# A change to a kernel

A Trainium2 kernel in raw Bass. Each change is traced through the code before it is run; then its result is given, and at the end why.

## The inputs

From the reference program:

~~~python
D_MODEL = 1024
BATCH = 1
SEQ = 256
DEPTH = 2
HEAD_DIM = 64
ROPE_THETA = 500000.0
ROPE_FRAC = 4
EPS = 1e-6
Q_BLOCK = 128
A_WIDTH = D_MODEL // 2
A_GROUPS = 4
A_GDIM = A_WIDTH // A_GROUPS
A_CHUNK = 128
B_HEADS = 8
B_QK_DIM = 32
B_V_DIM = 2 * B_QK_DIM
B_WIDTH = B_HEADS * B_V_DIM
C_WIDTH = D_MODEL // 2
C_KERNEL = 31
D_HEADS = 8
D_KV_GROUPS = 2
D_WIDTH = D_HEADS * HEAD_DIM
CMP_BLOCK = 32
CMP_STRIDE = 16
CMP_HIDDEN = 2 * HEAD_DIM
SLC_BLOCK = 64
SLC_TOPK = 16
WINDOW = 512
MEM_TOKENS = 256
M_HEADS = 4
M_WIDTH = M_HEADS * HEAD_DIM
MIX_WIDTH = A_WIDTH + B_WIDTH + M_WIDTH
EVEN_SPLITS = (A_WIDTH, A_WIDTH, A_WIDTH,
               2 * B_HEADS * B_QK_DIM, 2 * B_HEADS * B_QK_DIM, B_WIDTH, B_WIDTH,
               M_WIDTH, M_WIDTH)
ODD_SPLITS = (C_WIDTH, C_WIDTH, C_WIDTH,
              D_WIDTH, 6 * D_KV_GROUPS * HEAD_DIM, 3 * D_HEADS, D_WIDTH,
              M_WIDTH, M_WIDTH)
EVEN_IN = sum(EVEN_SPLITS)
ODD_IN = sum(ODD_SPLITS)
D_RNN = D_MODEL
def setup_inputs(seed=0):
    out = dict(first_inputs(seed))
    for name, value in second_inputs(seed + 1).items():
        if name != "x":
            out[name + "_2"] = value
    return out
def setup_inputs(seed=0):
    import zlib
    import numpy as np
    out = dict(_drawn_inputs(seed))
    spreads = {}
    factors = {'mem_norm': 7.841,
     'l0_a_vnorm': 4.243,
     'l0_b_qnorm': 2.963,
     'l0_b_knorm': 2.703,
     'l0_b_lk1': 2.986,
     'l0_b_lq2': 8.0,
     'l0_b_subln': 3.196,
     'l0_m_qnorm': 8.0,
     'l0_m_knorm': 8.0,
     'l1_c_conv_b': 3.689,
     'l1_c_norm': 3.106,
     'l1_d_qnorm': 7.143,
     'l1_d_knorm': 7.319,
     'l1_d_cmp_pos_k': 8.0,
     'l1_d_cmp_pos_v': 8.0,
     'l1_m_qnorm': 8.0,
     'l1_m_knorm': 8.0,
     'norm_mix_g_2': 2.896,
     'norm_ffn_g_2': 3.319,
     'lru_ba_2': 8.0,
     'lru_bx_2': 5.959,
     'kv_ada_b_2': 6.417,
     'kv_norm_g_2': 8.0,
     'mla_kv_latent_g_2': 8.0,
     'mla_q_latent_g_2': 8.0,
     'final_g_2': 2.812}
    for name, (base, spread) in spreads.items():
        noise = np.random.default_rng([zlib.crc32(name.encode()), seed]).standard_normal(out[name].shape)
        drawn = base * np.exp(spread * noise) if base else spread * noise
        out[name] = __import__('jax').numpy.asarray(drawn.astype(out[name].dtype))
    for name, factor in factors.items():
        out[name] = (out[name] * factor).astype(out[name].dtype)
    return out
~~~

## The kernel

This version passes the check below. Parts that the changes do not touch are left out, as marked.

~~~python
import math
from contextlib import ExitStack
import numpy as np
import concourse.bass as bass
from concourse import mybir
F32 = mybir.dt.float32
F32R = mybir.dt.float32r
I32 = mybir.dt.int32
U32 = mybir.dt.uint32
ALU = mybir.AluOpType
ACT = mybir.ActivationFunctionType
AX = mybir.AxisListType
P = 128
S = 256
NT = S // P
D = 1024
# ... lines 17 to 20 left out
B_HEADS, B_DK, B_DV = 8, 32, 64
M_HEADS, HD = 4, 64
# ... lines 23 to 25 left out
CMP_BLOCK, CMP_STRIDE = 32, 16
# ... lines 27 to 33 left out
MLA_HEADS, QK_NOPE, QK_ROPE, V_HEAD = 16, 64, 32, 64
QK = QK_NOPE + QK_ROPE
Q_LORA, KV_LORA = 384, 256
# ... lines 37 to 43 left out
FUNCS = {"gelu_tanh": ACT.Gelu_apprx_tanh, "silu": ACT.Silu, "sigmoid": ACT.Sigmoid, "copy": ACT.Copy}
VECTORS = [("mem_norm", 8), ("l0_norm", 8), ("l1_norm", 8), ("l0_a_bs", 4), ("l1_c_conv_w", 124),
# ... lines 46 to 62 left out
        self.own, self.counts, self.eng = own, counts, None
    def on(self, eng):
        self.eng = eng
        return self
    def __call__(self, ins, sem=None, wait=True):
        sem = self.own if sem is None else sem
        ins.then_inc(sem, 1)
        n = self.counts.get(sem.num, 0) + 1
        self.counts[sem.num] = n
# ... lines 72 to 74 left out
def build(nc, I, out, upto=99):
    ctx = ExitStack()
    counts = {}
    lasting = lambda name: ctx.enter_context(nc.semaphore(name))
    of_stage, cleared = [], []
    def sem(name):
        of_stage.append(nc.alloc_semaphore(name))
        return of_stage[-1]
# ... lines 83 to 97 left out
    at = [BASE]
    def place(name, shape, dt=F32, size=None):
# ... lines 100 to 108 left out
    ident = place("ident", [P, P])
# ... lines 110 to 112 left out
    X = place("x_res", [P, NT, D])
# ... lines 114 to 116 left out
    at[0] = AUX
# ... lines 118 to 127 left out
    for name, rows in VECTORS:
# ... lines 129 to 144 left out
        def __call__(self, name, shape, dt=F32):
# ... lines 146 to 150 left out
    zone = Zone()
    bank_pair = nc.alloc_psum_tensor("bank_pair", [P, 2, 512], F32)
    banks = [bank_pair[:, i, :] for i in range(2)] + [nc.alloc_psum_tensor(f"bank{i}", [P, 512], F32) for i in range(2, 8)]
# ... lines 154 to 156 left out
    acc_ready = lasting("acc_ready")
    acc_free = {"a": lasting("acc_free_act"), "v": lasting("acc_free_dve")}
# ... lines 159 to 222 left out
    owners = []
    def acc_bank(g):
        return banks[g % 4]
    def wait_acc_free(pe, g):
        if g >= 4:
            o = owners[g - 4]
            pe.wait_ge(acc_free[o], owners[:g - 3].count(o))
    def load_small(eng, pairs):
        for dst, src in pairs:
# ... lines 232 to 240 left out
        for _ in range(n):
# ... lines 242 to 274 left out
    def project(name, lhs, evac, owner, K=KD, width=None, chunks=None, ahead=3, mod_steps=0,
                beside=None, norm_next=False):
# ... lines 277 to 285 left out
        owners.extend(owner(i, t) for i, _, _, _, t in todo)
        m0 = modulation.steps
        plan = mod_steps if type(mod_steps) is list else [mod_steps] * len(todo)
        before = lambda j: m0 + sum(plan[:max(j, 0)])
# ... lines 290 to 324 left out
    def project_split(name, src, evac, owner, K=KD, parts=None, mod_steps=0, norm_next=False):
# ... lines 326 to 332 left out
        owners.extend(owner(i, t) for i, t in todo)
# ... lines 334 to 416 left out
        zone.at = mark
    def project_rows(name, rows, order, evac, normed_at, gains=None, gated=False, ready=None, at_act=None, at_dve=None,
                     at_pe=None, mod_steps=(0, 0), plain=0):
        if not stage():
            return
        K = len(order)
# ... lines 423 to 574 left out
        zone.at = mark
# ... lines 576 to 582 left out
        owners.extend(owner(g) for g in range(groups))
# ... lines 584 to 622 left out
    def inverse_root(f, v, y, t, mean_done, root_done, eng, done=None):
# ... lines 624 to 641 left out
    def turned_rows(xn, jobs):
# ... lines 643 to 654 left out
        def on_dve(dve):
            for k in range(0, KD, 2):
                dve.wait_ge(tr_done, k + 1)
                got = banks[4 + k % 4][:, 0:S]
                for d, mult, add in jobs:
                    if add is None:
                        ins = nc.vector.tensor_scalar(d[:, k, :], got, mult[:, k:k + 1], None, ALU.mult)
                    else:
                        ins = nc.vector.tensor_scalar(d[:, k, :], got, mult[:, k:k + 1], add[:, k:k + 1], ALU.mult, ALU.add)
# ... lines 664 to 696 left out
    def transpose_all(pieces, loads=()):
# ... lines 698 to 701 left out
        freed = {"a": sem(f"tr{n}_free_act"), "v": sem(f"tr{n}_free_dve")}
        v0 = small[0] + 16 * len(loads)
        with StageBlock() as block:
# ... lines 705 to 717 left out
            def body(eng, who, get):
                f = get.on(eng)
                for i, (dst, src) in enumerate(pieces):
# ... lines 721 to 725 left out
                    for j, (d, lo, hi) in enumerate(parts):
                        if who == "a":
                            ins = nc.scalar.activation(d, banks[i % 8][lo:hi, 0:r], ACT.Copy)
                        else:
                            ins = nc.vector.tensor_copy(d, banks[i % 8][lo:hi, 0:r])
# ... lines 731 to 737 left out
    def group_norms(f, eng, ss, todo, mean_done, root_done, sq):
        p = todo[0][0].shape[0]
        at, c = [], 0
        for src, _, _, _ in todo:
# ... lines 742 to 744 left out
        for i in range(len(todo) + 2):
            if i < len(todo):
                src, _, _, d = todo[i]
# ... lines 748 to 771 left out
        for i in range(len(todo) + 1):
            now = None
            if i < len(todo):
                src, dst, _, d = todo[i]
# ... lines 776 to 778 left out
            if i >= 1:
                src, dst, gain, d = todo[i - 1]
# ... lines 781 to 792 left out
        before = None
# ... lines 794 to 817 left out
    def attention(units, score_banks=(0, 1, 6, 7), beside=None):
# ... lines 819 to 825 left out
        SB = len(s_bank)
# ... lines 827 to 833 left out
        with StageBlock() as block:
# ... lines 835 to 887 left out
            def _(dve):
                f = dve_f.on(dve)
                inverted = {}
                for i in range(N + 5):
                    if "dve" in also:
                        also["dve"](f, dve, i)
                    if i < N:
# ... lines 895 to 900 left out
                        if u["mask"] is None:
                            ins = nc.vector.tensor_scalar(s, s_bank[i % SB][:, 0:nk], u["scale"], None, ALU.mult)
                        else:
                            ins = nc.vector.scalar_tensor_tensor(s, s_bank[i % SB][:, 0:nk], u["scale"], u["mask"],
                                                                 ALU.mult, ALU.add)
                        f(ins, s_taken, wait=False)
                    if 1 <= i <= N:
                        m, u = i - 1, units[i - 1]
                        dve.wait_ge(s_taken, m + 1)
                        ins = nc.vector.tensor_reduce(st[:, m % 8, 0:1], s_sb[m % 4][:, 0:u["nk"]], AX.X, ALU.max, negate=True)
# ... lines 911 to 932 left out
                    if i >= 5:
# ... lines 934 to 938 left out
                        if u["add"]:
                            dve.wait_ge(out_done, j)
                            ins = nc.vector.scalar_tensor_tensor(u["out"], bank, inv, u["out"], ALU.mult, ALU.add)
                        else:
                            ins = nc.vector.tensor_scalar(u["out"], bank, inv, None, ALU.mult)
# ... lines 944 to 948 left out
        zone.at = mark
# ... lines 950 to 1006 left out
    def first_block():
# ... lines 1008 to 1030 left out
        with StageBlock() as block:
# ... lines 1032 to 1088 left out
            def _(act):
                f = act_f.on(act)
                def squares(who):
                    rows, loaded_rows, done, c, _ = jobs[who]
# ... lines 1093 to 1101 left out
                def scale(who):
                    rows, loaded_rows, done, c, _ = jobs[who]
# ... lines 1104 to 1107 left out
                def copy(who, k):
                    _, _, done, _, gain = jobs[who]
                    act.wait_ge(done["turned"], k + 1)
                    if who == "x":
                        act.wait_ge(src_low, KD)
                    f(nc.scalar.activation(HT[:, k, :], banks[4 + k % 4][:, 0:S], ACT.Copy, scale=gain[:, k:k + 1]),
                      done["copied_act"], wait=False)
# ... lines 1115 to 1150 left out
            def _(dve):
                f = dve_f.on(dve)
                v = nc.vector
                def mean(who):
                    rows, loaded_rows, done, c, _ = jobs[who]
# ... lines 1156 to 1162 left out
                def scale(who):
                    rows, loaded_rows, done, c, _ = jobs[who]
# ... lines 1165 to 1169 left out
                def copy(who, k):
                    _, _, done, _, gain = jobs[who]
                    dve.wait_ge(done["turned"], k + 1)
                    if who == "x":
                        dve.wait_ge(src_high, KD)
                        dve.wait_ge(src_low, KD)
                    f(v.tensor_scalar(HT[:, k, :], banks[4 + k % 4][:, 0:S], gain[:, k:k + 1], None, ALU.mult),
                      done["copied_dve"], wait=False)
# ... lines 1178 to 1226 left out
    def ranges_evac(dst, ranges, width):
        def evac(f, who, i, t, bank, free):
# ... lines 1229 to 1231 left out
            for j, (a, b, fn) in enumerate(parts):
                last = j == len(parts) - 1
                if who == "v":
                    ins = nc.vector.tensor_copy(dst[:, t, a:b], bank[:, a - c0:b - c0])
                else:
                    ins = nc.scalar.activation(dst[:, t, a:b], bank[:, a - c0:b - c0], FUNCS[fn])
# ... lines 1238 to 1254 left out
        def evac(f, who, i, t, bank, free, x_done=None):
# ... lines 1256 to 1264 left out
    zone.at = behind_rows
# ... lines 1266 to 1289 left out
    def even_input():
# ... lines 1291 to 1332 left out
        at = {}
        def dve_work(f, dve):
# ... lines 1335 to 1347 left out
            heads = mem_k.rearrange("p t (g d) -> p t g d", d=HD)
# ... lines 1349 to 1435 left out
        with StageBlock() as block:
# ... lines 1437 to 1444 left out
            def _(dve):
# ... lines 1446 to 1449 left out
                for q, (i, k) in enumerate(slices):
# ... lines 1451 to 1463 left out
                    while debt > 0:
# ... lines 1465 to 1472 left out
                        got = next(work, None)
# ... lines 1474 to 1648 left out
        zone.at = mark
# ... lines 1650 to 1661 left out
    def even_output():
        squared, mean_done, root_done, rows_b, rows_m = (
            sem(f"even_out_{x}") for x in ("squared", "mean", "root", "rows_b", "rows_memory"))
        heads = lambda a: a.rearrange("p t (h d) -> p t h d", d=B_DV)
# ... lines 1666 to 1690 left out
        zone.at = subln_end
# ... lines 1692 to 1696 left out
    zone.at = keep_first
# ... lines 1698 to 1720 left out
    CT = conv_tile("conv_in_t", [P, C_BLOCKS, PAD + S])
    CY = conv_tile("conv_out_t", [P, C_BLOCKS, S])
# ... lines 1723 to 1746 left out
    def odd_input():
# ... lines 1748 to 1764 left out
        turned_act, turned_dve, _, turn_ahead, turn_behind = turned_rows(odd_rows, [(HT, C("l1_norm", 0, 8), None)])
        flat = lambda a, w: P1[:, :, a:a + w]
        heads = lambda a, w: P1[:, :, a:a + w].rearrange("p t (g d) -> p t g d", d=HD)
        rows_of = [(1536, 512, dg[:, 0, :], 0, 0), (K_SLC, P, dg[:, 1, :], 1024, 16), (K_WIN, P, dg[:, 1, :], 1280, 20)]
        COLS0, COLS1, M_COL, C_COL = slice(0, 24), slice(24, 34), 24, 32
        with StageBlock() as block:
# ... lines 1771 to 1867 left out
            def _(act):
# ... lines 1869 to 1879 left out
                def squares(b, a, w, o, after):
                    act.wait_ge(acc_free["a"], evacuated(after))
# ... lines 1882 to 1898 left out
                act.wait_ge(acc_free["a"], evacuated(7))
# ... lines 1900 to 1916 left out
                for i in range(2):
                    act.wait_ge(acc_ready, gc + i + 1)
                    nc.scalar.activation(HID[:, i, :, :].rearrange("p g n -> p (g n)"), banks[6 + i][:, 0:D_GROUPS * N_CMP],
                                         ACT.Silu).then_inc(acc_free["a"], 1)
                act.wait_ge(acc_free["a"], hidden_done)
# ... lines 1922 to 1941 left out
                act.wait_ge(k_turned, 1)
# ... lines 1943 to 1954 left out
            def _(dve):
                f = dve_f.on(dve)
                v = nc.vector
                def ready():
                    dve.wait_ge(dve_order, counts[dve_order.num])
                def conv(lo, hi):
                    for k in range(lo, hi):
                        ready()
                        for b in range(C_BLOCKS):
                            w = C("l1_c_conv_w", C_BLOCKS * k + b)
                            if k == 0:
                                ins = v.tensor_scalar(CY[:, b, :], CT[:, b, 0:S], w, C("l1_c_conv_b", b), ALU.mult, ALU.add)
                            else:
                                ins = v.scalar_tensor_tensor(CY[:, b, :], CT[:, b, k:k + S], w, CY[:, b, :], ALU.mult, ALU.add)
                            f(ins, conv_done if k == C_KERNEL - 1 and b == C_BLOCKS - 1 else None, wait=False)
# ... lines 1970 to 1985 left out
                dve.wait_ge(acc_free["a"], evacuated(3))
# ... lines 1987 to 2015 left out
                for a, w, _, _, c in rows_of:
                    f(v.tensor_tensor(heads(a, w), heads(a, w), spread_cols(c, w // HD), ALU.mult), wait=False)
                ready()
                for a, w, gain, _, _ in rows_of:
                    f(v.tensor_tensor(heads(a, w), heads(a, w), spread_gain(gain, w // HD), ALU.mult), wait=False)
                ready()
                o, half = 768, 8
                turns = []
# ... lines 2024 to 2052 left out
                f(v.tensor_tensor(heads(M_Q, 256), heads(M_Q, 256), spread_cols(M_COL, 4), ALU.mult), wait=False)
                f(v.tensor_tensor(KC[:, :, :], KC[:, :, :], kc_inv, ALU.mult), wait=False)
                ready()
                f(v.tensor_tensor(heads(M_Q, 256), heads(M_Q, 256), spread_gain(mg[:, :], 4), ALU.mult), normed[1], wait=False)
# ... lines 2057 to 2084 left out
    zone.at = cmp_mark
# ... lines 2086 to 2096 left out
    cmp_scored, cmp_shifted, cmp_exped, cmp_weighed, cmp_turned, cmp_copied, cmp_out, cmp_stored = (
        sem(f"cmp_{x}") for x in ("scored", "shifted", "exped", "weighed", "turned", "copied", "out", "stored"))
# ... lines 2099 to 2210 left out
        zone.at = odd_mix_end
# ... lines 2212 to 2217 left out
    zone.at = WORK
# ... lines 2219 to 2246 left out
        zone.at = mark
    LP = CONV_WIDTH - 1
    RC = zone("rec_in_t", [P, KD, LP + S])
    GT = zone("gate_t", [P, KD, S])
    XC = zone("conv_t", [P, KD, S])
# ... lines 2252 to 2262 left out
    def lru_block():
# ... lines 2264 to 2269 left out
        at = {job: g0 + n for n, job in enumerate(order)}
# ... lines 2271 to 2282 left out
        turned_act, turned_dve, _, turn_ahead, turn_behind = turned_rows(lru_rows, [(HT, GM[:, 0, :], sh1)])
        with StageBlock() as block:
# ... lines 2285 to 2299 left out
            def _(pe):
                def wide_group(g, w, cols):
# ... lines 2302 to 2311 left out
                    last.then_inc(acc_ready, 1)
                for job in order:
# ... lines 2314 to 2319 left out
                    else:
# ... lines 2321 to 2329 left out
                        last.then_inc(acc_ready, 1)
# ... lines 2331 to 2336 left out
                for n, half in enumerate(halves):
                    for i in range(2):
                        w = slots[outs[i] % 3][:, 0:KD * 512].rearrange("p (k n) -> p k n", k=KD)
                        for t in range(NT):
# ... lines 2341 to 2348 left out
                            if n:
                                last.then_inc(acc_ready, 1)
                keep_streaming(banks[7], 8)
            @block.scalar
            def _(act):
                def freed(ins):
                    ins.then_inc(acc_free["a"], 1)
                    counts[acc_free["a"].num] = counts.get(acc_free["a"].num, 0) + 1
                def gelu(n):
                    g = at[("gel", n)]
                    act.wait_ge(acc_ready, g + 1)
                    freed(nc.scalar.activation(GT[:, 2 * n:2 * n + 2, :].rearrange("p a b -> p (a b)"), acc_bank(g)[:, :], ACT.Gelu))
                def sigmoids(n):
                    for kind, dst, name in (("r", R, "lru_ba_2"), ("i", IG, "lru_bx_2")):
                        g = at[(kind, n)]
                        act.wait_ge(acc_ready, g + 1)
                        for j in range(2):
                            ins = nc.scalar.activation(dst[:, 2 * n + j, :], acc_bank(g)[:, j * S:(j + 1) * S], ACT.Sigmoid,
# ... lines 2367 to 2379 left out
                for n in range(4):
                    g = at[("rec", n)]
                    act.wait_ge(acc_ready, g + 1)
# ... lines 2383 to 2403 left out
            def _(dve):
                f = dve_f.on(dve)
                v = nc.vector
                def conv(n):
                    dve.wait_ge(acc_free["a"], evacuated("rec", n))
                    for k in range(CONV_WIDTH):
                        for b in (2 * n, 2 * n + 1):
                            w = C("lru_conv_w_2", KD * k + b)
                            if k == 0:
                                ins = v.tensor_scalar(XC[:, b, :], RC[:, b, 0:S], w, C("lru_conv_b_2", b), ALU.mult, ALU.add)
                            else:
                                ins = v.scalar_tensor_tensor(XC[:, b, :], RC[:, b, k:k + S], w, XC[:, b, :], ALU.mult, ALU.add)
                            if k == CONV_WIDTH - 1:
                                ins.then_inc(conv_done, 1)
                            else:
                                f(ins, wait=(b == 2 * n + 1))
# ... lines 2420 to 2434 left out
                def decays(n):
                    for p in (2 * n, 2 * n + 1):
                        dve.wait_ge(acc_free["a"], evacuated("r", p))
                        for b in (2 * p, 2 * p + 1):
                            v.tensor_scalar(R[:, b, :], R[:, b, :], SPL[:, 0, b:b + 1], None, ALU.mult).then_inc(la_ready, 1)
                    dve.wait_ge(acc_free["a"], evacuated("i", 2 * n + 1))
# ... lines 2441 to 2447 left out
                def states(n):
# ... lines 2449 to 2454 left out
                    dve.wait_ge(acc_free["a"], evacuated("gel", 2 * n + 1))
# ... lines 2456 to 2490 left out
                for i in range(2):
                    for t in range(NT):
                        g = gout + 2 * i + t
                        xs, tmp = X[:, t, i * 512:(i + 1) * 512], TMP[:, 0:512]
                        dve.wait_ge(acc_ready, g + 1)
# ... lines 2496 to 2501 left out
    def peer(l, q_name, rows_in, jobs_in, gate_cols, normed_at=None, gains=None):
        zone.at = WORK
        zone.limit = WORK_END - SLOT
# ... lines 2505 to 2528 left out
        if stage():
# ... lines 2530 to 2539 left out
            with StageBlock() as block:
# ... lines 2541 to 2550 left out
                def _(pe):
                    def score(h):
# ... lines 2553 to 2555 left out
                        pe.wait_ge(acc_free["a"], owners[:g0 + g + 1].count("a"))
# ... lines 2557 to 2564 left out
                    for h in range(H):
# ... lines 2566 to 2579 left out
                        last.then_inc(acc_ready, 1)
# ... lines 2581 to 2590 left out
                def _(act):
# ... lines 2592 to 2599 left out
                    for h in range(H):
                        act.wait_ge(acc_ready, g0 + h + 1)
                        if h >= 2:
                            act.wait_ge(scored, h - 1)
                        f(nc.scalar.activation(QT[:, h % 2, :, :].rearrange("p a b -> p (a b)"),
                                               acc_bank(g0 + h)[:, :], ACT.Copy), acc_free["a"], wait=False)
# ... lines 2606 to 2627 left out
                def _(dve):
                    f = dve_f.on(dve)
                    v = nc.vector
                    rows = [(i, t) for i in range(2) for t in range(NT)]
# ... lines 2632 to 2766 left out
        def ring(name, shape, dt=F32):
# ... lines 2768 to 2791 left out
        if stage():
# ... lines 2793 to 2799 left out
            def at_least(eng, s, value):
                if type(value) is not int or value > 0:
                    eng.wait_ge(s, value)
# ... lines 2803 to 2805 left out
            with StageBlock() as block:
# ... lines 2807 to 2817 left out
                def _(dve):
                    def step(n, s):
                        at_least(dve, built, n - R4 + 1)
                        rows = row.unsqueeze(1)
# ... lines 2822 to 2874 left out
                def _(act):
# ... lines 2876 to 2889 left out
                    nc.scalar.activation(stats[:, 56 + l:57 + l], ident[:, 0:1], ACT.Gelu)
# ... lines 2891 to 2904 left out
        if stage():
# ... lines 2906 to 2911 left out
            if l == 0:
                tile_loaded = [sem(f"late_tile_loaded{i}") for i in range(4)]
                tile_used, row_ready = sem("late_tile_used"), sem("late_row_ready")
                TILES = nc.alloc_sbuf_tensor_at("late_tiles", [P, 4, D], F32, offset=WORK)
# ... lines 2916 to 2923 left out
            def end_tile(name, shape, dt=F32):
                t = nc.alloc_sbuf_tensor_at(f"{name}{l}", [P] + shape, dt, offset=end_at[0])
                end_at[0] += (int(np.prod(shape)) * 4 + 31) // 32 * 32
                return t
            DIAG, ONES, ROW = end_tile("gate_diag", [KD, P]), end_tile("gate_ones", [P]), end_tile("gate_columns", [D])
            GS, XN, FG = end_tile("gated_sum", [NT, 2, 512]), end_tile("final_rows", [NT, D]), end_tile("final_gain", [D])
# ... lines 2930 to 2944 left out
            def rows(b):
                return slice(b * P, (b + 1) * P) if type(b) is int else bass.ds(b * P, P)
            with StageBlock() as block:
                @block.sync
                def _(sp):
                    def step(b, k):
                        if type(b) is int and b < DEEP + 2:
                            at_least(sp, v_low, b - 3)
                            slot, done = v_slot(b, k)
                            sp.dma_start(slot, v_dram[rows(b), :]).then_inc(done, 16)
                        else:
# ... lines 2956 to 2959 left out
                            sp.dma_start(UR[:, k, :], u_dram[rows(b), :]).then_inc(u_loaded[k], 16)
                            sp.wait_ge(v_low, b - 1)
                            sp.dma_start(VR[:, k, :], v_dram[rows(b), :]).then_inc(v_loaded[k], 16)
# ... lines 2963 to 3110 left out
                def _(dve):
# ... lines 3112 to 3151 left out
                    def gate_columns():
# ... lines 3153 to 3156 left out
                        for half in range(2):
                            c = slice(4 * half, 4 * half + 4)
                            f(nc.vector.tensor_tensor(DIAG[:, c, :], ident[:, :].unsqueeze(1).broadcast_to([P, 4, P]),
# ... lines 3160 to 3186 left out
                    else:
                        f(nc.vector.tensor_scalar(stats[:, 0:NT], stats[:, 0:NT], 1.0 / D, EPS, ALU.mult, ALU.add), mean_done)
# ... lines 3189 to 3195 left out
        zone.at = WORK
        return XN
    zone.at = WORK
    HKV = zone("h_kv_t", [P, KD, S])
    latent_start = zone.at
    next_sh1, next_sc1, _, _, next_sc2, _ = mods(48)
# ... lines 3202 to 3204 left out
                               (4, MOD[:, 104:112], C("kv_norm_g_2", 0, 8))):
            f(nc.vector.scalar_tensor_tensor(GM[:, i, :], scale, 1.0, gain, ALU.add, ALU.mult), wait=False)
    latent_rows = peer(0, "peer_q0", peer_rows, [(HT, GM[:, 1, :], sh2)], g2, LATENT_ROWS_AT, latent_gains)
    assert modulation.steps == modulation.total or upto < 99
    sh1, sc1, g1, sh2, sc2, g2 = mods(48)
    zone.at = latent_start
    DKV = zone("latent_kv", [P, NT, 288])
# ... lines 3212 to 3218 stand in the diff
    lg = zone("latent_gains", [P, KV_LORA + Q_LORA])
    ss = zone("sums", [P, 3, 16])
    posi = zone("positions", [P, NT], I32)
    posri = zone("positions_row", [P, S], I32)
    posf = zone("positions_f", [P, NT])
    posrf = zone("positions_row_f", [P, S])
    frq = zone("freqs", [P, 16])
    ang = zone("angles", [P, 6, NT, 16])
    pmask = zone("pos_mask", [P, NT, S])
    load_early += [(lg[:, 0:KV_LORA], bcast(I["mla_kv_latent_g_2"])), (lg[:, KV_LORA:], bcast(I["mla_q_latent_g_2"][0])),
                   (posri[:, :], bcast(I["positions_2"][0])), (frq[:, :], bcast(I["freqs"]))]
    load_early += [(posi[:, t:t + 1], I["positions_2"][0, t * P:(t + 1) * P].rearrange("(p o) -> p o", o=1))
# ... lines 3231 to 3237 stand in the diff
        pd, pq, pkv, pu = (pn[x][0] for x in ("dkv", "dq", "ukv", "uq"))
# ... lines 3239 to 3264 stand in the diff
                issue_early(sp)
                for p in (pd, pq, pkv, pu):
                    load_panels(sp, p + 3)
            v0 = small[0]
            @block.tensor
            def _(pe):
                def rows(g, lhs, w, n):
                    wait_acc_free(pe, g)
                    K = w.shape[1]
                    for k in range(K):
                        if g == gd:
                            turn_ahead(pe, k)
                        last = nc.tensor.matmul(acc_bank(g)[:, 0:n], lhs(k), w[:, k, :], start=(k == 0), stop=(k == K - 1))
# ... lines 3278 to 3296 stand in the diff
                    rows(gd + t, lambda k: HKV[:, k, t * P:(t + 1) * P], wd, 288)
                wq = slots[pq % 3][:, 0:KD * Q_LORA].rearrange("p (k n) -> p k n", k=KD)
                wait_panel(pe, pq)
                for t in range(NT):
                    rows(gq + t, lambda k: HT[:, k, t * P:(t + 1) * P], wq, Q_LORA)
                pe.wait_ge(kv_normed, NT)
                for k in range(2):
                    for t in range(NT):
                        c = (2 * k + t) * P
                        last = nc.tensor.transpose(banks[4][:, c:c + P], DKV[:, t, k * P:(k + 1) * P], ident[:, :])
                last.then_inc(lt_turned, 1)
# ... lines 3308 to 3353 stand in the diff
                if len(dst.shape) == 3:
                    got = got.rearrange("p (a b) -> p a b", a=dst.shape[1])
                ins = nc.scalar.activation(dst, got, ACT.Copy) if who == "a" else nc.vector.tensor_copy(dst, got)
                ins.then_inc(acc_free[who], 1)
                counts[acc_free[who].num] += 1
            @block.scalar
            def _(act):
                turned_act(act)
                act.wait_ge(sin_in, 1)
                nc.scalar.activation(ang[:, 2:4, :, :].rearrange("p i t h -> p (i t h)"),
                                     ang[:, 0:2, :, :].rearrange("p i t h -> p (i t h)"), ACT.Sin).then_inc(sin_out, 1)
                rows_out(act, "a", gd, DKV[:, 0, :], 288)
                act.wait_ge(*freed(gd))
                nc.scalar.activation(sq[:, 0:KV_LORA], DKV[:, 0, 0:KV_LORA], ACT.Square, accum_out=ss[:, 0, 0:1]).then_inc(kv_squared, 1)
                act.wait_ge(kv_mean, 1)
                nc.scalar.activation(ss[:, 1, 0:2], ss[:, 0, 0:2], ACT.Sqrt).then_inc(kv_root, 1)
                rows_out(act, "a", gq, DQ[:, 0, :], Q_LORA)
                act.wait_ge(*freed(gq))
                act.wait_ge(kv_squared, 1)
                nc.scalar.activation(sq[:, 0:Q_LORA], DQ[:, 0, :], ACT.Square, accum_out=ss[:, 0, 2:3]).then_inc(q_squared, 1)
                act.wait_ge(lt_turned, 1)
# ... lines 3375 to 3397 stand in the diff
                v = nc.vector
                turned_dve(dve)
                def ready():
                    dve.wait_ge(dve_order, counts[dve_order.num])
                def norm(T, n, cols, gain, squares, mean, root, normed):
                    f(v.scalar_tensor_tensor(sq[:, 512:512 + n], T[:, 1, 0:n], 1.0, T[:, 1, 0:n], ALU.mult, ALU.mult,
                                             accum_out=ss[:, 0, cols.start + 1:cols.stop]))
# ... lines 3405 to 3407 left out
                    for t in range(NT):
                        c = cols.start + t
                        f(v.scalar_tensor_tensor(T[:, t, 0:n], T[:, t, 0:n], ss[:, 1, c:c + 1], gain, ALU.mult, ALU.mult), normed,
                          wait=False)
                def rope(x1, x2, shape, done):
                    cos, sin = (ang[:, i, :, :] if len(shape) == 3 else ang[:, i, :, :].unsqueeze(2).broadcast_to(shape)
                                for i in (3, 2))
                    n = int(np.prod(shape[1:]))
                    if len(shape) == 3:
                        view = lambda i: sq[:, i * n:(i + 1) * n].rearrange("p (t h) -> p t h", t=NT)
                    else:
                        view = lambda i: sq[:, i * n:(i + 1) * n].rearrange("p (t g h) -> p t g h", t=NT, h=16)
                    ready()
                    for i, (x, y) in enumerate(((x1, cos), (x2, sin), (x1, sin), (x2, cos))):
                        f(v.tensor_tensor(view(i), x, y, ALU.mult), wait=False)
                    ready()
                    f(v.tensor_tensor(x1, view(0), view(1), ALU.subtract), done, wait=False)
                    f(v.tensor_tensor(x2, view(2), view(3), ALU.add), done, wait=False)
                    dve.wait_ge(done, counts[done.num])
# ... lines 3427 to 3439 left out
                f(v.tensor_scalar(flat(1), flat(1), -1.0, math.pi / 2, ALU.mult, ALU.add), sin_in)
                rows_out(dve, "v", gd + 1, DKV[:, 1, :], 288)
                dve.wait_ge(*freed(gd + 1))
                norm(DKV, KV_LORA, slice(0, 2), lg[:, 0:KV_LORA], kv_squared, kv_mean, kv_root, kv_normed)
                rows_out(dve, "v", gq + 1, DQ[:, 1, :], Q_LORA)
                dve.wait_ge(*freed(gq + 1))
# ... lines 3446 to 3464 stand in the diff
                    v=[VN[:, k, h * V_HEAD:(h + 1) * V_HEAD] for k in range(NT)], scale=QK ** -0.5,
                    mask=pmask[:, t, :], coef=None, out=AO[:, t, h * V_HEAD:(h + 1) * V_HEAD], add=False, guard=False)
               for h in range(MLA_HEADS) for t in range(NT)])
    def latent_output():
        diag_ready, row_ready, row_stored = (sem(f"latent_out_{x}") for x in ("diag_ready", "row_ready", "row_stored"))
        v = nc.vector
        zone.at = WORK
# ... lines 3472 to 3474 left out
        def dve_diag(f, dve):
            f(v.memset(ones[:, :], 1.0), wait=False)
            f(v.tensor_tensor(diag[:, :, :], ident[:, :].unsqueeze(1).broadcast_to([P, KD, P]),
                              g1.unsqueeze(2).broadcast_to([P, KD, P]), ALU.mult), diag_ready)
        def pe_row(pe):
            pe.wait_ge(diag_ready, 1)
            pe.wait_ge(acc_free["v"], owners[:first_group[pn["mla_out"][0]]].count("v"))
            pe.wait_ge(acc_free["a"], owners[:first_group[pn["mla_out"][0]]].count("a"))
# ... lines 3483 to 3492 left out
        row_banks = [acc_bank(g + 2), acc_bank(g + 3)]
# ... lines 3494 to 3496 left out
    peer(1, "peer_q1", peer_rows, [(HT, GM[:, 3, :], sh2)], g2)
    ctx.close()
def expert_blocks(u):
    layers, experts, d = u.shape
    return u.reshape(layers, experts // P, P, d // P, P).transpose(0, 1, 4, 3, 2).reshape(layers, experts, d)
def group_in_turn(w):
# ... lines 3503 to 3508 stand in the diff
    rows = np.concatenate([np.asarray(vectors[name], dtype=np.float32).reshape(-1, P) for name, _ in VECTORS])
    tiles = (len(rows) + P - 1) // P
    out = np.zeros((P, tiles * P), dtype=np.float32)
    out[:, 0:len(rows)] = rows.T
    return out
_HOST = ("rope4", "rope8", "ropec", "freqs")
def kernel(**inputs):
    import numpy as _np
# ... lines 3517 to 3521 left out
    for name, value in [*inputs.items(), *rope_constants().items(), ("vector_cols", vector_columns(inputs))]:
        if name in cols_only:
            continue
        if name == "l0_a_ws":
            value = _np.asarray(value).swapaxes(1, 2)
        if name == "l1_w_in":
            value = group_in_turn(_np.asarray(value))
        if name in ("l1_d_cmp_pos_k", "l1_d_cmp_pos_v"):
            value = _np.asarray(value).reshape(CMP_BLOCK // 2, 2 * HD).T
        if name == "ada_w_2":
# ... lines 3532 to 3537 stand in the diff
            value = _np.asarray(value).swapaxes(3, 4)
        a = _np.ascontiguousarray(value)
        arrays[f"in_{name}"] = a
        args[name] = nc.dram_tensor(f"in_{name}", a.shape, mybir.dt.from_np(a.dtype), kind="ExternalInput").ap()
    out = nc.dram_tensor("out", (1, S, D), F32, kind="ExternalOutput").ap()
    build(nc, args, out)
    r = _run(nc, [arrays], core_ids=[0])
    return r.results[0]["out"]
~~~

## The check

Each version is built for the chip and then run in the instruction-level simulator with its race detector on. The run must end, and the outputs must be finite and agree with the reference within bounds. A version can fail by a data race, a semaphore race, a deadlock, NaN or inf, wrong values, a read of memory that it has not written, or a refusal by the build. The simulator fills memory that was never written with NaN and refuses most reads of bytes that still belong to an earlier tile.

## Change 1, to the kernel above

~~~diff
--- before.py
+++ after.py
@@ -3212,7 +3212,8 @@
     DQ = zone("latent_q", [P, NT, Q_LORA])
     LT = zone("latent_kv_t", [P, 2, S])
     QLT = zone("latent_q_t", [P, 3, S])
-    KN = zone("k_rows", [P, NT, MLA_HEADS, QK])
+    QR = zone("q_rope_rows", [P, NT, MLA_HEADS, QK_ROPE])
+    zone.at += NT * MLA_HEADS * QK_NOPE * 4
     VN = zone("v_rows", [P, NT, D])
     QN = zone("q_rows", [P, NT, MLA_HEADS, QK])
     sq = zone("squares", [P, D])
@@ -3231,7 +3232,7 @@
                    for t in range(NT)]
     QTM = zone("q_heads_t", [QK, MLA_HEADS, S])
     KTM = zone("k_heads_t", [QK, MLA_HEADS, S])
-    ROPE_HEADS = ((0, 5), (5, 10), (10, 16))
+    ROPE_HEADS = ((0, 8), (8, 16))
     def latent_input():
         if not stage():
             return
@@ -3239,26 +3240,19 @@
         owners.extend("av" * 9)
         gd, gq, gkv, gu = (first_group[p] for p in (pd, pq, pkv, pu))
         freed = lambda g: (acc_free[owners[g]], owners[:g + 1].count(owners[g]))
-        (sin_in, sin_out, kv_squared, kv_mean, kv_root, kv_normed, k_turned, k_spread, lt_turned, lt_copied,
-         q_squared, q_mean, q_root, q_normed, ql_turned, ql_copied, heads_turned, q_roped) = (
+        (sin_in, sin_out, kv_squared, kv_mean, kv_root, kv_normed, k_roped, kr_turned, lt_turned, lt_copied,
+         q_squared, q_mean, q_root, q_normed, ql_turned, ql_copied, qr_turned, q_roped) = (
             sem(f"latent_{x}") for x in (
-                "sin_in", "sin_out", "kv_squared", "kv_mean", "kv_root", "kv_normed", "k_turned", "k_spread", "lt_turned",
-                "lt_copied", "q_squared", "q_mean", "q_root", "q_normed", "ql_turned", "ql_copied", "heads_turned", "q_roped"))
-        copied = {who: sem(f"latent_heads_copied_{who}") for who in "av"}
+                "sin_in", "sin_out", "kv_squared", "kv_mean", "kv_root", "kv_normed", "k_roped", "kr_turned", "lt_turned",
+                "lt_copied", "q_squared", "q_mean", "q_root", "q_normed", "ql_turned", "ql_copied", "qr_turned", "q_roped"))
         turned_act, turned_dve, _, turn_ahead, turn_behind = turned_rows(
             latent_rows, [(HKV, GM[:, 4, :], MOD[:, 96:104]), (HT, GM[:, 2, :], sh1)])
         flat = lambda i: ang[:, i, :, :].rearrange("p t h -> p (t h)")
-        qn_flat = lambda t: QN[:, t, :, :].rearrange("p h d -> p (h d)")
         MAGIC = 12582912.0
         C1, C2 = 6.28125, TWO_PI - 6.28125
         C2H = float(np.float32(C2))
         C3 = float(C2 - C2H)
         PI = 3.1415925
-        turns = [(KTM, KN, 2 * n) for n in range(8)] + [(QTM, QN, 2 * n) for n in range(8)]
-        def dst_of(c, t):
-            if c < 2:
-                return KN[:, t, 8 * c:8 * c + 8, 0:QK_NOPE]
-            return VN[:, t, 512 * (c - 2):512 * (c - 2) + 512]
         with StageBlock() as block:
             @block.sync
             def _(sp):
@@ -3278,19 +3272,23 @@
                         if g == gd:
                             turn_behind(pe, k)
                     last.then_inc(acc_ready, 1)
-                def turn_heads(lo, hi):
-                    for n in range(lo, hi):
-                        dst, src, h = turns[n]
-                        if n >= 4:
-                            who = "av"[n % 2]
-                            pe.wait_ge(copied[who], (n - 4) // 2 + 1)
-                        elif n < 3:
-                            pe.wait_ge(ql_copied, 2)
-                        for i in range(2):
-                            for t in range(NT):
-                                c = (2 * i + t) * P
-                                last = nc.tensor.transpose(banks[4 + n % 4][0:QK, c:c + P], src[:, t, h + i, :], ident[:, :])
-                        last.then_inc(heads_turned, 1)
+                def head_pairs(g, src, w, m):
+                    wait_acc_free(pe, g)
+                    K = src.shape[1]
+                    for x in range(2):
+                        for k in range(K):
+                            last = nc.tensor.matmul(acc_bank(g)[:, x * S:(x + 1) * S], w[:, k, (2 * m + x) * P:(2 * m + x + 1) * P],
+                                                    src[:, k, :], start=(k == 0), stop=(k == K - 1))
+                    last.then_inc(acc_ready, 1)
+                def turn_rope(n):
+                    pe.wait_ge(q_roped, 2 * n + 2)
+                    for b in range(2):
+                        h = 8 * n + 4 * b
+                        for t in range(NT):
+                            c = (2 * b + t) * P
+                            last = nc.tensor.transpose(banks[4 + n][:, c:c + P], QR[:, t, h:h + 4, :].rearrange("p h d -> p (h d)"),
+                                                       ident[:, :])
+                    last.then_inc(qr_turned, 1)
                 wd = slots[pd % 3][:, 0:KD * 288].rearrange("p (k n) -> p k n", k=KD)
                 wait_panel(pe, pd)
                 for t in range(NT):
@@ -3308,46 +3306,46 @@
                 wait_panel(pe, pkv)
                 pe.wait_ge(lt_copied, 1)
                 wk = slots[pkv % 3][:, 0:4 * D].rearrange("p (k n) -> p k n", k=4)
-                for c in range(4):
-                    w = wk[:, 2 * (c // 2):2 * (c // 2) + 2, 512 * (c % 2):512 * (c % 2) + 512]
+                for m in range(4):
+                    head_pairs(gkv + m, LT, wk, m)
+                pe.wait_ge(q_normed, NT)
+                for k in range(3):
                     for t in range(NT):
-                        rows(gkv + 2 * c + t, lambda k: LT[:, k, t * P:(t + 1) * P], w, 512)
-                    if c == 1:
-                        pe.wait_ge(q_normed, NT)
-                        for k in range(3):
-                            for t in range(NT):
-                                o = (2 * (k % 2) + t) * P
-                                last = nc.tensor.transpose(banks[5 + k // 2][:, o:o + P], DQ[:, t, k * P:(k + 1) * P], ident[:, :])
-                            if k:
-                                last.then_inc(ql_turned, 1)
+                        o = (2 * (k % 2) + t) * P
+                        last = nc.tensor.transpose(banks[5 + k // 2][:, o:o + P], DQ[:, t, k * P:(k + 1) * P], ident[:, :])
+                    if k:
+                        last.then_inc(ql_turned, 1)
+                for c in range(2):
+                    for t in range(NT):
+                        rows(gkv + 4 + 2 * c + t, lambda k: LT[:, k, t * P:(t + 1) * P], wk[:, 2:4, 512 * c:512 * c + 512], 512)
                 wait_panel(pe, pu)
                 pe.wait_ge(ql_copied, 2)
                 wu = slots[pu % 3][:, 0:3 * MLA_HEADS * QK].rearrange("p (k n) -> p k n", k=3)
-                for c in range(3):
-                    for t in range(NT):
-                        rows(gu + 2 * c + t, lambda k: QLT[:, k, t * P:(t + 1) * P], wu[:, :, 512 * c:512 * c + 512], 512)
-                    if c == 0:
-                        for t in range(NT):
-                            pe.wait_ge(*freed(gkv + 2 + t))
-                        pe.wait_ge(k_spread, NT)
-                        turn_heads(0, 4)
-                    if c == 1:
-                        turn_heads(4, 8)
-                        pe.wait_ge(q_roped, 2)
-                        turn_heads(8, 10)
-                pe.wait_ge(q_roped, 4)
-                turn_heads(10, 13)
-                pe.wait_ge(q_roped, 6)
-                turn_heads(13, 16)
-            def copy_heads(eng, who, lo, hi):
-                for n in range(lo, hi):
-                    if "av"[n % 2] != who:
-                        continue
-                    dst, _, h = turns[n]
-                    eng.wait_ge(heads_turned, n + 1)
-                    d, got = dst[:, h:h + 2, :].rearrange("p h s -> p (h s)"), banks[4 + n % 4][0:QK, :]
-                    ins = nc.scalar.activation(d, got, ACT.Copy) if who == "a" else nc.vector.tensor_copy(d, got)
-                    ins.then_inc(copied[who], 1)
+                for t in range(NT):
+                    rows(gu + t, lambda k: QLT[:, k, t * P:(t + 1) * P], wu[:, :, D:], 512)
+                pe.wait_ge(k_roped, 2)
+                for t in range(NT):
+                    last = nc.tensor.transpose(banks[7][0:QK_ROPE, t * P:(t + 1) * P], DKV[:, t, KV_LORA:288], ident[:, :])
+                last.then_inc(kr_turned, 1)
+                for m in range(4):
+                    head_pairs(gu + 2 + m, QLT, wu, m)
+                    if m in (1, 2):
+                        turn_rope(m - 1)
+            def copy(who, dst, src):
+                return nc.scalar.activation(dst, src, ACT.Copy) if who == "a" else nc.vector.tensor_copy(dst, src)
+            def pairs_out(eng, who, g, T, m, rows=(0, 1)):
+                eng.wait_ge(acc_ready, g + 1)
+                for x in rows:
+                    got = acc_bank(g)[x * QK_NOPE:(x + 1) * QK_NOPE, :].rearrange("p (a s) -> p a s", a=2)
+                    ins = copy(who, T[0:QK_NOPE, 4 * m + x:4 * m + 4:2, :], got)
+                if owners[g] == who:
+                    ins.then_inc(acc_free[who], 1)
+                    counts[acc_free[who].num] += 1
+            def rope_out(eng, who, n):
+                eng.wait_ge(qr_turned, n + 1)
+                for i in range("av".index(who), 4, 2):
+                    got = banks[4 + n][i * QK_ROPE:(i + 1) * QK_ROPE, :].rearrange("p (a s) -> p a s", a=2)
+                    copy(who, QTM[QK_NOPE:QK, 8 * n + i:8 * n + 8:4, :], got)
             def rows_out(eng, who, g, dst, n):
                 eng.wait_ge(acc_ready, g + 1)
                 got = acc_bank(g)[:, 0:n]
@@ -3375,23 +3373,23 @@
                 nc.scalar.activation(LT[:, :, :].rearrange("p k s -> p (k s)"), banks[4][:, :], ACT.Copy).then_inc(lt_copied, 1)
                 act.wait_ge(q_mean, 1)
                 nc.scalar.activation(ss[:, 1, 2:4], ss[:, 0, 2:4], ACT.Sqrt).then_inc(q_root, 1)
-                for c in range(2):
-                    rows_out(act, "a", gkv + 2 * c, dst_of(c, 0), 512)
-                act.wait_ge(k_turned, 2)
-                for t in range(NT):
-                    nc.scalar.activation(KN[:, t, :, QK_NOPE:QK], DKV[:, t, KV_LORA:288].unsqueeze(1)
-                                         .broadcast_to([P, MLA_HEADS, QK_ROPE]), ACT.Copy).then_inc(k_spread, 1)
+                for m in (0, 2):
+                    pairs_out(act, "a", gkv + m, KTM, m)
                 act.wait_ge(ql_turned, 1)
                 nc.scalar.activation(QLT[:, 0:2, :].rearrange("p k s -> p (k s)"), banks[5][:, :], ACT.Copy).then_inc(ql_copied, 1)
                 act.wait_ge(ql_turned, 2)
                 nc.scalar.activation(QLT[:, 2, :], banks[6][:, 0:S], ACT.Copy).then_inc(ql_copied, 1)
-                for c in range(2, 4):
-                    rows_out(act, "a", gkv + 2 * c, dst_of(c, 0), 512)
-                for c in range(3):
-                    rows_out(act, "a", gu + 2 * c, qn_flat(0)[:, 512 * c:512 * c + 512], 512)
-                    if c < 2:
-                        copy_heads(act, "a", 4 * c, 4 * c + 4)
-                copy_heads(act, "a", 8, 16)
+                for c in range(2):
+                    rows_out(act, "a", gkv + 4 + 2 * c, VN[:, 0, 512 * c:512 * c + 512], 512)
+                rows_out(act, "a", gu, QR[:, 0, :, :].rearrange("p h d -> p (h d)"), 512)
+                act.wait_ge(kr_turned, 1)
+                for n in range(2):
+                    copy("a", KTM[QK_NOPE:QK, 8 * n:8 * n + 8, :], banks[7][0:QK_ROPE, 0:S].unsqueeze(1).broadcast_to([QK_ROPE, 8, S]))
+                pairs_out(act, "a", gu + 2, QTM, 0)
+                rope_out(act, "a", 0)
+                pairs_out(act, "a", gu + 4, QTM, 2)
+                rope_out(act, "a", 1)
+                pairs_out(act, "a", gu + 5, QTM, 3, rows=(0,))
             @block.vector
             def _(dve):
                 f = dve_f.on(dve)
@@ -3446,19 +3444,22 @@
                 norm(DQ, Q_LORA, slice(2, 4), lg[:, KV_LORA:], q_squared, q_mean, q_root, q_normed)
                 dve.wait_ge(sin_out, 1)
                 dve.wait_ge(*freed(gd))
-                rope(DKV[:, :, KV_LORA:KV_LORA + 16], DKV[:, :, KV_LORA + 16:288], [P, NT, 16], k_turned)
+                rope(DKV[:, :, KV_LORA:KV_LORA + 16], DKV[:, :, KV_LORA + 16:288], [P, NT, 16], k_roped)
                 for t in range(NT):
                     f(v.tensor_scalar(pmask[:, t, :], posrf[:, :], posf[:, t:t + 1], NEG, ALU.is_gt, ALU.mult), wait=False)
-                for c in range(4):
-                    rows_out(dve, "v", gkv + 2 * c + 1, dst_of(c, 1), 512)
-                for c, (h0, h1) in enumerate(ROPE_HEADS):
-                    rows_out(dve, "v", gu + 2 * c + 1, qn_flat(1)[:, 512 * c:512 * c + 512], 512)
-                    for t in range(NT):
-                        dve.wait_ge(*freed(gu + 2 * c + t))
-                    rope(QN[:, :, h0:h1, QK_NOPE:QK_NOPE + 16], QN[:, :, h0:h1, QK_NOPE + 16:QK], [P, NT, h1 - h0, 16], q_roped)
-                    if c < 2:
-                        copy_heads(dve, "v", 4 * c, 4 * c + 4)
-                copy_heads(dve, "v", 8, 16)
+                for m in (1, 3):
+                    pairs_out(dve, "v", gkv + m, KTM, m)
+                for c in range(2):
+                    rows_out(dve, "v", gkv + 5 + 2 * c, VN[:, 1, 512 * c:512 * c + 512], 512)
+                rows_out(dve, "v", gu + 1, QR[:, 1, :, :].rearrange("p h d -> p (h d)"), 512)
+                for t in range(NT):
+                    dve.wait_ge(*freed(gu + t))
+                for h0, h1 in ROPE_HEADS:
+                    rope(QR[:, :, h0:h1, 0:16], QR[:, :, h0:h1, 16:QK_ROPE], [P, NT, h1 - h0, 16], q_roped)
+                pairs_out(dve, "v", gu + 3, QTM, 1)
+                rope_out(dve, "v", 0)
+                rope_out(dve, "v", 1)
+                pairs_out(dve, "v", gu + 5, QTM, 3, rows=(1,))
     latent_input()
     AO = QN[:, :, :, :].rearrange("p t h d -> p (t h d)")[:, 0:NT * D].rearrange("p (t n) -> p t n", t=NT)
     attention([dict(qT=QTM[:, h, t * P:(t + 1) * P], kT=KTM[:, h, :], nk=S,
@@ -3503,6 +3504,9 @@
     d = w.shape[0]
     q = w[:, 1536:2048].reshape(d, D_GROUPS, D_HEADS // D_GROUPS, HD).swapaxes(1, 2).reshape(d, 512)
     return np.concatenate([w[:, :1536], q, w[:, 2048:]], axis=1)
+def nope_then_rope(w):
+    heads = w.reshape(*w.shape[:2], MLA_HEADS, QK)
+    return np.concatenate([heads[..., :QK_NOPE].reshape(*w.shape[:2], -1), heads[..., QK_NOPE:].reshape(*w.shape[:2], -1)], axis=2)
 def vector_columns(vectors):
     gains = [np.asarray(vectors[f"l{l}_m_knorm"]) for l in range(2) for _ in range(2)]
     vectors = {**vectors, "mem_k_gain": np.concatenate(gains)}
@@ -3532,6 +3536,8 @@
             value = _np.asarray(value).swapaxes(1, 2)
         if name == "kv_ada_w_2":
             value = _np.asarray(value).swapaxes(0, 1)
+        if name == "mla_w_uq_2":
+            value = nope_then_rope(_np.asarray(value))
         if name == "peer_u_2":
             value = expert_blocks(_np.asarray(value))
         if name == "peer_sub_keys_2":
~~~

### Trace

Step 1. The hunks, in order.
- Zone: `KN` becomes `QR` [P, 2, 16, 32] plus a skip of `NT * MLA_HEADS * QK_NOPE * 4` bytes.
- `ROPE_HEADS` becomes two ranges of 8 heads.
- Semaphores: `k_roped`, `kr_turned`, `qr_turned` replace `k_turned`, `k_spread`, `heads_turned`; the `copied` pair goes.
- PE: `turn_heads` is replaced by `head_pairs` (acc banks 0-3) and `turn_rope` (banks 4, 5).
- PE body: K pairs, QL transposes (banks 5, 6), V rows, Q rope rows, the k-rope transposes (bank 7), Q pairs.
- Evacuation: `copy`, `pairs_out`, `rope_out` write `KTM`/`QTM` directly.
- ACT and DVE bodies are reordered to match.
- Host: `nope_then_rope` permutes the columns of `mla_w_uq_2`.

Step 2. Space. `KN` took 2·16·96·4 = 12288 bytes per partition. `QR` takes 2·16·32·4 = 4096 and the skip 8192, 12288 together. `VN`, `QN` and everything later keep their addresses. `QN` is no longer written, but `AO` is a view of it and attention writes it with `add=False`, so the printed lines show no read before a write.

Step 3. Group numbering. `"av" * 9` gives 18 groups: gd 2, gq 2, gkv 8, gu 6. New use of gkv: m = 0..3 for K, then `gkv + 4 + 2 * c + t` up to gkv+7. New use of gu: gu, gu+1, then `gu + 2 + m` up to gu+5. The PE issues them in ascending order, so `acc_ready` counts match g + 1. ACT drains gkv, +2, +4, +6, gu, gu+2, gu+4. DVE drains gkv+1, +3, +5, +7, gu+1, gu+3, gu+5. Parities agree with the owners, and each engine's `acc_free` rises in group order.

Step 4. Does `head_pairs` put heads where `pairs_out` expects them? For x it multiplies columns (2m+x)·128, heads 4m+2x and 4m+2x+1, into bank columns x·256. So partition block r (0 or 64), column half a holds head 4m+2a+r. `pairs_out` with x = r writes `T[0:QK_NOPE, 4 * m + x:4 * m + 4:2, :]`, heads 4m+r and 4m+r+2. For m=0, r=1: heads 1, 3. For m=3, r=0: 12, 14. These agree. K is 2 for `LT` (wk rows 0, 1, the K half, as the old `2 * (c // 2)` selected) and 3 for `QLT`. The highest column is 8·128 = 1024.

Step 5. Two accumulation groups share one bank. The loop is x outside, k inside: x=0 has stopped before x=1 issues `start`. The Trainium skill's PSUM page says `first_mm` clears bits, not data, over the bank; x=0 adds nothing afterwards, so its sums stay. Stationary 128×128, moving 128×256 and 512 fp32 per bank are legal.

Step 6. Host permutation. `heads` is [.., 16, 96]; nope parts flatten to 1024 columns, rope parts to 512. `wu[:, :, D:]` is the 512 rope columns, landing in `QR` as head·32 + d. `reshape(*w.shape[:2], MLA_HEADS, QK)` needs a three-dimensional weight. The weight's shape is not printed; the sibling `I["mla_q_latent_g_2"][0]` has a leading layer axis, which fits [1, 384, 1536].

Step 7. Q rope. Each call has n = 2·8·16 = 256, four views, 1024 columns: exactly `sq`'s width D. ACT's squares in `sq` precede `q_squared`, and `q_normed` work depends on them; the body of that wait is in left-out lines 3405 to 3407. The DVE waits `freed(gu)` and `freed(gu + 1)`, so both rows of `QR` are in place. Each call adds 2 to `q_roped` and waits for it before the next, so `2 * n + 2` is met by exactly the right writes.

Step 8. `turn_rope`. For n=0: b=0 heads 0-3, b=1 heads 4-7, columns (2b+t)·128. After transposition partition block i holds head 8n+4b+i. `QTM[QK_NOPE:QK, 8 * n + i:8 * n + 8:4, :]` takes heads 8n+i and 8n+i+4, with a = b. n=1, i=3 gives 11 and 15. Correct. Partition starts 0, 32, 64, 96 with 32 rows into 64..95 are aligned to quadrants; moving from block 64 to 0 uses ordinary operand starts in dim 0.

Step 9. Can bank reuse race?
- Bank 4: ACT's `LT` copy increments `lt_copied`, which the PE waited for before wk.
- Bank 5: `pe.wait_ge(ql_copied, 2)` comes earlier.
- Bank 7: the earlier reader in this stage is `turned_act`. The PE has waited `ql_copied` from ACT, issued after that reader on its in-order queue.

All three are held by waits already passed.

Step 10. Do two engines collide in one bank? Bank 4 and bank 5: ACT reads blocks 0 and 2, DVE blocks 1 and 3. Bank of gu+5: ACT reads partitions 0-63, DVE 64-127. The PSUM page reports different quadrants of one bank as clean on trn2. SBUF outputs are disjoint heads or partitions.

Step 11. For gu+5 only the owner DVE increments, so ACT's read is not counted in `acc_free`. No later group in this stage reuses that bank; the next user lies past the `StageBlock`. ACT's `rope_out`, the `KTM` rope copies and its last `pairs_out` also carry no increment, and attention reads those tiles. The old code's `copied` had no waiter in attention either, so the stage end did the ordering; whether it also covers instructions without an increment rests on `StageBlock`, which is left out.

Step 12. k rope. `DKV[:, t, KV_LORA:288]` is [128, 32], output [32, 128] at `banks[7][0:QK_ROPE]`, after both `k_roped` increments. ACT broadcasts it with 8·256 = 2048 elements per copy, below the ScalarE page's 4K PSUM limit. All 16 heads are filled by n = 0, 1.

Step 13. Deadlock walk. The PE at gkv..gkv+3 needs gd..gq+1 freed, which happens before any wait on the new groups. `q_normed` needs ACT's `q_root`, issued before ACT's first `pairs_out`. ACT's `ql_turned` wait follows groups the PE has already issued; gkv+4..+7 need gkv..+3 freed, and DVE reaches its pair after the k rope, which depends only on `sin_out` and gd. The PE then reaches gu, gu+1, `k_roped`, gu+2, gu+3, `turn_rope(0)`. DVE ropes need only gu, gu+1. gu+4 needs gu, gu+5 needs gu+1. ACT's order gu, `kr_turned`, gu+2, `qr_turned` 1, gu+4, `qr_turned` 2, gu+5 follows the PE's. No cycle.

Step 14. Early writes. `KTM` is now written at gkv instead of after the head transposes. Anything aliasing it would have to be a tile last used in an earlier stage. No live aliasing shows.

Step 15. Weighing: layout, counts, banks and order all close. The riskiest access is ACT's uncounted read of gu+5's lower half beside DVE's upper half, closed within the stage by `x * QK_NOPE` keeping the quadrants apart, and after it by the unseen stage end. The version is expected to pass, the remaining doubt being a race at that boundary.

Verdict before the run: it passes the check (chance of passing: 80 in 100).

### Result

The version passed the check. It also gave the right result on a Trainium2 chip.

## Why change 1 passed

A near version failed with a data race:

~~~text
RaceCondition: Single-core race (core 0)
WRITE(latent_gate_diag_13446) without proper synchronization with prior op READ(q_rows_95_12168) which is PE instruction #5844, but this WRITE is only synchronized with PE instructions through #5840.
Prior Instruction I-13481 :  PE Matmult out=[dt.float32@bank4_set+128:[[512, 128], [1, 128]]] in=[dt.float32@ident_52_set:[[128, 128], [1, 128]], dt.float32@q_rows_95_12168_set+1536:[[3072, 128], [1, 128]]] start_tensor_calc=True stop_tensor_calc=True is_transpose=True tile_size=(128, 128) tile_position=(0, 0)  update:S[rows15_turned]++1
[cut]
~~~

From that version to this one:

~~~diff
--- before.py
+++ after.py
@@ -3214,4 +3214,5 @@
     QLT = zone("latent_q_t", [P, 3, S])
     QR = zone("q_rope_rows", [P, NT, MLA_HEADS, QK_ROPE])
+    zone.at += NT * MLA_HEADS * QK_NOPE * 4
     VN = zone("v_rows", [P, NT, D])
     QN = zone("q_rows", [P, NT, MLA_HEADS, QK])
~~~

The riskiest point is the smaller `QR`. `KN` took 2·16·96·4 = 12288 bytes per partition and `QR` takes 4096, so `zone.at += NT * MLA_HEADS * QK_NOPE * 4` restores the missing 8192. `VN`, `QN` and all later tiles keep their old addresses.

The near version lacks that line, so `VN` and `QN` sit 8192 bytes lower. `AO` is a view of `QN`. The message names the pair: a write to `latent_gate_diag` and a PE transpose reading `q_rows` at element 1536, which is row block t=1, column 512 of `AO`. The printed `dve_diag` has no wait for that transpose; the message says the write is ordered only through PE #5840, while the read is #5844.

From `WORK`, `HKV`, `DKV`, `DQ`, `LT`, `QLT` and `QR` take 22784 bytes. Without the skip `QN` starts at 30976 and the read covers 37120 to 37632; with it `QN` starts at 39168. So the reported bytes lie inside `VN` in this version. `VN` is read only by attention, likely finished before the diagonal is written. Where `diag` starts is left out.

The same `dve_diag` stands in the kernel before the change; the 12288 bytes of `KN` protected it. The rule, that a write needs order against an earlier read of its bytes, comes from the message.

The trace in hindsight. The forecast was right. Step 2 decided it: 4096 + 8192 = 12288, so later tiles keep their addresses. It did not ask which later stage reuses those bytes, and step 15 ranked the read of gu+5 as riskiest instead. Step 14 rested on a guess ("Anything aliasing it would have to be"), step 6 on an unprinted weight shape, step 7 partly on left-out lines and step 11 on the left-out `StageBlock`. The run settles these doubts for the simulator, and the separate chip run gave the right result; no message says how the stage end orders copies without an increment.

To carry over. When a tile in a bump-allocated zone shrinks, recompute the addresses of the tiles behind it and check which later stage's tiles, placed from the same start, then share bytes with reads that nothing orders.
